# A change to a kernel

A Trainium2 kernel in raw Bass. Each change is traced through the code before it is run; then its result is given, and at the end why.

## The inputs

From the reference program:

~~~python
D_MODEL = 1024
BATCH = 1
SEQ = 512
DEPTH = 1
HEAD_DIM = 64
ATTN_HEADS = 8
ATTN_KV_HEADS = 2
ATTN_GROUP = ATTN_HEADS // ATTN_KV_HEADS
RET_HEADS = 8
ATTN_WIDTH = ATTN_HEADS * HEAD_DIM
KV_WIDTH = ATTN_KV_HEADS * HEAD_DIM
RET_WIDTH = RET_HEADS * HEAD_DIM
MIX_WIDTH = ATTN_WIDTH + RET_WIDTH
IN_PROJ = ATTN_WIDTH + 2 * KV_WIDTH + 4 * RET_WIDTH
WINDOW = 128
BLOCK = 128
RET_CHUNK = 128
ROPE_THETA = 10000.0
D_FF = -(-8 * D_MODEL // (3 * 256)) * 256
EPS = 1e-6
NEG_INF = -1e30
D_FF_2 = 2816
MLSTM_HEADS = 4
MLSTM_DQK = 128
MLSTM_DV = 256
MLSTM_CHUNK = 64
CONV_WIDTH = 4
FOX_HEADS = 16
FOX_DH = 64
FOX_BLOCK = 128
N_MOD = 9
MLSTM_QK = MLSTM_HEADS * MLSTM_DQK
MLSTM_V = MLSTM_HEADS * MLSTM_DV
FOX_W = FOX_HEADS * FOX_DH
MIX_SPLITS = (MLSTM_QK, MLSTM_QK, MLSTM_V, MLSTM_V, MLSTM_HEADS, MLSTM_HEADS, FOX_W, FOX_W, FOX_W, FOX_HEADS, D_MODEL, D_MODEL)
MIX_WIDTH_2 = 2 * MLSTM_QK + 2 * MLSTM_V + 2 * MLSTM_HEADS + 3 * FOX_W + FOX_HEADS + 2 * D_MODEL
def setup_inputs(seed=0):
    out = dict(first_inputs(seed))
    for name, value in second_inputs(seed + 1).items():
        if name != "x":
            out[name + "_2"] = value
    return out
def setup_inputs(seed=0):
    import zlib
    import numpy as np
    out = dict(_drawn_inputs(seed))
    spreads = {}
    factors = {'attn_norm_w': 2.814,
     'q_norm_w': 8.0,
     'k_norm_w': 8.0,
     'attn_sink': 8.0,
     'ret_norm_w': 6.735,
     'ffn_norm_w': 4.19,
     'b_ada_2': 4.579,
     'ffn1_norm_g_2': 8.0,
     'mix_norm_g_2': 8.0,
     'conv_b_2': 64.0,
     'mlstm_norm_g_2': 64.0,
     'fox_q_norm_g_2': 8.0,
     'fox_k_norm_g_2': 8.0,
     'ffn2_norm_g_2': 8.0,
     'conv_w_2': 8.0}
    for name, (base, spread) in spreads.items():
        noise = np.random.default_rng([zlib.crc32(name.encode()), seed]).standard_normal(out[name].shape)
        drawn = base * np.exp(spread * noise) if base else spread * noise
        out[name] = __import__('jax').numpy.asarray(drawn.astype(out[name].dtype))
    for name, factor in factors.items():
        out[name] = (out[name] * factor).astype(out[name].dtype)
    return out
~~~

## The kernel

This version passes the check below. Parts that the changes do not touch are left out, as marked.

~~~python
from contextlib import ExitStack
import numpy as np
import concourse.bass as bass
from concourse import mybir
F32 = mybir.dt.float32
F32R = mybir.dt.float32r
BF16 = mybir.dt.bfloat16
ALU = mybir.AluOpType
ACT = mybir.ActivationFunctionType
AX = mybir.AxisListType
P = 128
S = 512
D = 1024
KC = D // P
NB = S // P
DH = 64
# ... lines 17 to 19 left out
WC = KC * P
# ... lines 21 to 27 left out
DV = 256
# ... lines 29 to 35 left out
SLAB = {}
# ... lines 37 to 41 left out
    SLAB[_name], TILE[_name] = _n, _q
# ... lines 43 to 46 left out
for _name, _count in (("attn_norm", KC), ("ffn_norm", KC), ("ffn1_norm", KC), ("mix_norm", KC), ("ffn2_norm", KC),
# ... lines 48 to 50 left out
                      ("fox_q", FH // 2), ("fox_k", FH // 2), ("b_merge", 16), ("sel", MH), ("selp", FH // 2)):
# ... lines 52 to 54 left out
PRIMED = ("act_lo", "ada_acc", "evac0", "evac1", "f_qk", "m_conv", "m_nMd", "m_qk", "m_turned", "m_values",
          "m_weighted", "m_gated", "m_y", "mg", "mg_lo", "norm_sum", "probs_scaled", "rope_out", "row_split", "ssum",
          "w_lo", "x_lo", "y_lo", "yb_lo", "z_lo")
def build(nc, x_in, cols_in, const_in, rel_in, w_in, wd_in, ada_in, c_in, gates_in, out):
    ctx = ExitStack()
    with ctx:
        def sb(name, shape, dt=F32, scope=ctx):
            return scope.enter_context(nc.sbuf_tensor(name, shape, dt))
        sems = {}
        def sem(name):
            if name not in sems:
                sems[name] = ctx.enter_context(nc.semaphore(name))
            return sems[name]
        def primed(count):
            return count + 1
# ... lines 70 to 79 left out
        ident = sb("ident", [P, P])
        ones = sb("ones", [P, P])
        blk = sb("blk", [P, P])
        identb = sb("identb", [P, P], BF16)
        ge = sb("ge", [P, P])
        geb = sb("geb", [P, P], BF16)
        leb = sb("leb", [P, P], BF16)
        ssum = sb("ssum", [P, S])
        sqn = sb("sqn", [P, 2, S])
# ... lines 89 to 95 stand in the diff
        shs = sb("shs", [P, 3, KC, 2], F32R)
        fb = sb("fb", [P, 4])
        ffs = ExitStack()
        acth = sb("acth", [P, FC, S], F32R, ffs)
        actl = sb("actl", [P, FC, S], F32R, ffs)
        gsil = sb("gsil", [P, 2, S], F32, ffs)
        aprod = sb("aprod", [P, 2, S], F32, ffs)
        adaw = sb("adaw", [P, 2, D], F32, ffs)
        crow = sb("crow", [P, D], F32, ffs)
# ... lines 105 to 142 left out
        selp = sb("selp", [P, 2, P], F32R, mix)
        fsp = sb("fsp", [P, S], F32R, mix)
# ... lines 145 to 159 left out
        rden = sb("rden", [P, NB], F32, mls)
# ... lines 161 to 177 left out
        fox = ExitStack()
        fraw = sb("fraw", [P, 2, S], F32, fox)
        fsq = sb("fsq", [P, 2, S], F32, fox)
        frs = sb("frs", [P, 2, S], F32, fox)
        fq = sb("fq", [P, 2, S], F32, fox)
        fk = sb("fk", [P, 2, S], F32, fox)
        fvraw = sb("fvraw", [P, S], F32, fox)
        fv = sb("fv", [P, NB, P], F32, fox)
        fprob = sb("fprob", [P, 2, S], F32, fox)
        fpT = sb("fpT", [P, 2, S], F32, fox)
        ybh = sb("ybh", [P, KC, S], F32R, fox)
        ybl = sb("ybl", [P, KC, S], F32R, fox)
        fox.close()
# ... lines 191 to 195 left out
        mg = sb("mg", [P, 1, S], F32, mix)
        mix.close()
        bank = [ctx.enter_context(nc.psum_tensor(f"bank{i}", [P, S], F32)) for i in range(8)]
        proj = bank[0:2]
        def c1(name, i=0, rows=slice(0, P)):
            if isinstance(i, int):
                return col[rows, COL[name] + i:COL[name] + i + 1]
            return col[rows, bass.ds(i + COL[name], 1)]
# ... lines 204 to 211 stand in the diff
            return max(0, b - 1), min(NB - 1, b + 1)
        def halves(e):
            return slice(e * DH, e * DH + DH), slice(DH - e * DH, P - e * DH)
        def window(k):
            lo, hi = keys(k // 2)
            return (hi - lo + 1) * P
        SINK = 3 * P
        FIRST = {1: "ff0", 2: "ff1", 3: "mlstm", 4: "ff2"}
# ... lines 220 to 227 left out
        def _(sp):
# ... lines 229 to 236 left out
            def load_wide(i, per, n0, k):
                n = n0 - downs_before(n0) + k
                src = w_in[n] if i is None else w_in[bass.ds(i * per + n, 1)].rearrange("a p n -> (a p) n")
                load(n0 + k if i is None else i * per + (n0 + k), (n0 + k) % 2, src, WC)
# ... lines 241 to 253 left out
            def load_const(dst, at, n, name):
                sp.dma_start(dst[:], const_in[:, at:at + n]).then_inc(sem(name), 16)
# ... lines 256 to 308 left out
        def _(pool):
# ... lines 310 to 336 left out
            pool.wait_ge(sem("w_lo"), primed(SLAB["merge"] + 2))
# ... lines 338 to 342 left out
        def _(pe):
            def slab(n, s, b, uses, ih, il, chunks, first=True, last=True, ready=None, part=None):
                lo, hi = part or (0, len(chunks))
# ... lines 346 to 349 left out
                for j in range(lo, hi):
# ... lines 351 to 353 left out
                    W = slice(j * P, j * P + P)
                    for a, (w, v) in enumerate(((whi, ih), (whi, il), (wlo, ih))):
                        mm = nc.tensor.matmul(proj[b][:], w[:, s, W], v[:, k, :], start=first and j == 0 and a == 0,
# ... lines 357 to 359 left out
            def wide(name, i, per, s, ready=None, ih=xh, il=xl, part=None):
                slab(i * per + (SLAB[name] + s), s % 2, s % 2, i * (per // 2) + (TILE[name] + s) // 2, ih, il,
                     range(KC), ready=ready, part=part)
# ... lines 363 to 369 left out
            def unscaled(r, hi, lo, dst, at, j, done, rows=P):
                for k in range(KC):
# ... lines 372 to 383 left out
                    for a, (w, v) in enumerate(((hi, xh), (hi, xl), (lo, xh))):
                        mm = nc.tensor.matmul(dst, w(k), v[:, k, :], start=k == 0 and a == 0, stop=k == KC - 1 and a == 2,
# ... lines 386 to 401 left out
            def transpose_values(src, dst_bank, done):
                for b in range(NB):
                    tr = nc.tensor.transpose(dst_bank[:, b * P:(b + 1) * P], src[:, b * P:(b + 1) * P], ident[:])
                tr.then_inc(sem(done), 1)
            pe.wait_ge(sem("ones"), 1)
            def sums_and_turn(p):
# ... lines 408 to 411 left out
                for e in range(2):
                    H, O = halves(e)
# ... lines 414 to 423 left out
                    pe.wait_ge(sem("probs"), t * 8 + 2 * b)
# ... lines 425 to 441 left out
                    mm.then_inc(sem("scores"), 1)
            def win_turn(t, k):
                pe.wait_ge(sem("probs_scaled"), primed(t * 8 + (k + 1)))
                if k >= 2:
                    pe.wait_ge(sem("pT_copied"), t * 8 + (k - 1))
# ... lines 447 to 450 left out
                for j in range(window(k) // P):
                    tr = nc.tensor.transpose(bank[5 + k % 2][:, j * P:(j + 1) * P], prob[:, k % 2, j * P:(j + 1) * P], ident[:])
                tr.then_inc(sem("pT_ready"), 1)
            def win_values(t, b):
                lo, hi = keys(b)
                pe.wait_ge(sem("pT_copied"), t * 8 + (2 * b + 2))
# ... lines 457 to 461 left out
                for j in range(hi - lo + 1):
                    for e in range(2):
                        H = slice(e * DH, e * DH + DH)
                        mm = nc.tensor.matmul(bank[7][H, b * P:(b + 1) * P], vtok[:, lo + j, H], pT[:, e, j * P:(j + 1) * P],
                                              start=j == 0, stop=j == hi - lo, skip_group_check=True)
                mm.then_inc(sem("values"), 2)
# ... lines 468 to 471 left out
            def ret_keys_turn(t):
                pe.wait_ge(sem("rope_out"), primed(t * 2 + (QT + 2)))
                for b in range(NB):
                    tr = nc.tensor.transpose(bank[5][:, b * P:(b + 1) * P], rkf[:, b * P:(b + 1) * P], ident[:])
                tr.then_inc(sem("ret_kT"), 1)
            def ret_scores():
                for b in range(NB):
                    for e in range(2):
                        H, B = slice(e * DH, e * DH + DH), slice(b * P, (b + 1) * P)
                        mm = nc.tensor.matmul(bank[2 + e][:, B], rkf[H, B], rqf[H, B], start=True, stop=True, skip_group_check=True)
                        if b == NB - 1:
                            mm.then_inc(sem("ret_scores"), 1)
            def ret_states(t):
# ... lines 485 to 487 left out
                for e in range(2):
                    for b in range(NB):
                        mm = nc.tensor.matmul(kv[:, e, :, b], kz[:, b, e, :], rvtok[:, b, e * DH:e * DH + DH], start=True, stop=True,
                                              skip_group_check=True)
                mm.then_inc(sem("ret_kv"), 1)
            def ret_inner(t):
                pe.wait_ge(sem("ret_decayed"), t * 2 + 2)
                for b in range(NB):
                    for e in range(2):
                        H, B = slice(e * DH, e * DH + DH), slice(b * P, (b + 1) * P)
                        nc.tensor.matmul(bank[4][H, B], rvtok[:, b, H], prob[:, e, B], start=b == 0, stop=False, skip_group_check=True)
            def ret_cross(t):
# ... lines 500 to 502 left out
                for c in range(NB):
                    for e in range(2):
                        H, C = slice(e * DH, e * DH + DH), slice(c * P, (c + 1) * P)
                        at = 1 + e * NB * DH + c
                        mm = nc.tensor.matmul(bank[4][H, C], rst[:, at:at + NB * (DH - 1) + 1:NB], qx[:, e, C], start=False,
                                              stop=c == NB - 1, skip_group_check=True)
                mm.then_inc(sem("ret_values"), 1)
# ... lines 510 to 604 left out
            def mlstm_values(hd, b):
                pe.wait_ge(sem("m_weighted"), primed(hd * NB + (b + 1)))
                for c in range(b, NB):
                    mm = nc.tensor.matmul(bank[4 + c][:, 0:DV + 1], sT[:, b % 2, (c - b) * P:(c - b + 1) * P], mv[:, b, :],
                                          start=b == 0, stop=b == c, skip_group_check=True)
                mm.then_inc(sem("m_values"), 1)
            def mlstm_turn_back(hd):
                pe.wait_ge(sem("m_scaled"), hd * NB + NB)
                for j in range(2):
                    for c in range(NB):
                        tr = nc.tensor.transpose(bank[2 + j][:, c * P:(c + 1) * P], hm[:, c, j * P:(j + 1) * P], ident[:])
                    tr.then_inc(sem("m_back"), 1)
            def mlstm_head(hd, first=False):
                head = sel[:, bass.ds(hd, 1), :].rearrange("p a n -> p (a n)")
                for s in range(2, 5):
                    wide("mlstm", hd, 6, s)
# ... lines 621 to 624 left out
                wide("mlstm", hd, 6, 5, part=(0, KC // 2))
                if first:
                    pe.wait_ge(sem("frow"), 1)
                    for b in range(NB):
                        tr = nc.tensor.transpose(bank[6][:, b * 96:(b + 1) * 96], mf[:, b * P:(b + 1) * P], ident[0:96, 0:96])
                    tr.then_inc(sem("m_cols"), 1)
# ... lines 631 to 633 left out
                wide("mlstm", hd, 6, 5, part=(KC // 2, KC))
# ... lines 635 to 644 left out
                        mlstm_scores(hd, b + 2)
                wide("mlstm", hd, 6, 6)
                wide("mlstm", hd, 6, 7, part=(0, 6))
                mlstm_turn_back(hd)
                wide("mlstm", hd, 6, 7, part=(6, KC))
            slab(SLAB["mlstm"] + 1, 1, 1, (TILE["mlstm"] + 1) // 2, xh, xl, range(KC), ready=("x_lo", KC * 2))
            mlstm_head(0, first=True)
            with pe.Fori(0, MH - 1) as i:
                mlstm_head(i + 1)
# ... lines 654 to 691 stand in the diff
                for k in (s - 1, s):
                    pe.wait_ge(sem(f"evac{k % 2}"), primed(i * 3 + (TILE["fox"] + k) // 2 + 1))
            def fox_sums(s):
                for j, dst in enumerate((bank[4], proj[s % 2])):
                    for e in range(2):
                        O, R = halves(e) if j else (halves(e)[0],) * 2
                        nc.tensor.matmul(dst[O, :], blk[R, R], fsq[R, j, :], start=True, stop=True,
                                         skip_group_check=True).then_inc(sem("f_ss"), 1)
            def fox_turn_values(t, i, s):
                pe.wait_ge(sem(f"evac{s % 2}"), primed(i * 3 + (TILE["fox"] + s) // 2 + 1))
                transpose_values(fvraw, bank[4], "f_vT")
# ... lines 703 to 730 stand in the diff
                fox_values(t, NB - 1)
            wide("fox", 0, 6, 2, part=(0, 7))
            fox_squares(0, 1)
            fox_sums(1)
            wide("fox", 0, 6, 2, part=(7, KC))
            pe.wait_ge(sem("f_ln"), 1)
            wide("fox", 0, 6, 3, part=(0, 4))
# ... lines 738 to 743 stand in the diff
                    fox_pair(i, tt)
            fox_pair(FH // 4 - 1, 0)
            fox_pair(FH // 4 - 1, 1, more=False)
            wide("merge", 0, 4, 3, ih=ybh, il=ybl, ready=("yb_lo", 0))
            with pe.Fori(0, KC - 1) as m:
                wide("merge", m, 4, 4)
                wide("merge", m, 4, 5, ih=yah, il=yal)
                wide("merge", m, 4, 6)
                wide("merge", m, 4, 7, ih=ybh, il=ybl)
            with pe.Fori(0, N_OUT // 2) as i:
                for s in range(2):
                    wide("out2", i, 2, s, ih=mgh, il=mgl, ready=("mg_lo", 0))
# ... lines 756 to 758 left out
        def _(act):
            def split(i, per, n0, k, width):
                s = (n0 + k) % 2
                act.wait_ge(sem(f"raw_in{s}"), i * (8 * per) + ((n0 + k) // 2 * 16 + 16))
                if not isinstance(i, int) or i * per + n0 + k >= 2:
                    act.wait_ge(sem("mm_done"), i * per + (n0 + k - 1))
                nc.scalar.activation(whi[:, s, 0:width], raw[:, s, 0:width], ACT.Copy).then_inc(sem("w_hi"), 1)
            def width(name):
                return DC if name.startswith("down") else WC
            def steps(name, per, count, body, after=None, i0=0):
                def ahead_in(i, last):
                    def ahead(k):
                        if last and k >= per - 2:
                            if after:
                                split(0, 2, SLAB[after], k - (per - 2), width(after))
                        else:
                            split(i, per, SLAB[name] + i0 * per + 2, k, width(name))
# ... lines 776 to 785 left out
            def inverse_root(name, i, src, dst, width):
                nc.scalar.activation(dst, src, ACT.Ln, scale=1.0 / width, bias=epsc[:]).then_inc(sem(name + "_ln"), 1)
                act.wait_ge(sem(name + "_ln"), i + 1)
                nc.scalar.activation(dst, dst, ACT.Exp, scale=-0.5).then_inc(sem(name + "_rstd"), 1)
            def z_high(r, m, weight):
                nc.scalar.activation(chunk(xh, m), chunk(h, m), ACT.Identity, scale=weight(m)).then_inc(sem("z_hi"), 1)
            def norm(r, shift=None, splits={}):
                act.wait_ge(sem("norm_sum"), primed(r + 1))
                inverse_root("norm", r, bank[6][:], rstd[:], D)
                for c in range(KC):
# ... lines 796 to 800 left out
                    if shift is None:
                        nc.scalar.activation(xh[:, c, :], tmp[c % 3], ACT.Copy).then_inc(sem("x_hi"), 1)
                        continue
                    sh = modc[:, shift * KC + c:shift * KC + c + 1]
                    nc.scalar.activation(xh[:, c, :], tmp[c % 3], ACT.Identity, bias=sh).then_inc(sem("x_hi"), 1)
# ... lines 806 to 818 left out
            def first_norm():
                act.wait_ge(sem("norm_sum"), primed(1))
                nc.scalar.activation(ssum[:], bank[4][:], ACT.Copy).then_inc(sem("sumx"), 1)
                inverse_root("norm", 0, bank[4][:], rstd[:], D)
            def rope_tile(p):
                matmuls(p + 1)
                act.wait_ge(sem("rope_out"), primed(max(p - 1, 0)))
                for e in range(2):
                    H, O = halves(e)
# ... lines 828 to 831 left out
            def rope_roots(p):
                act.wait_ge(sem("rope_var"), p + 1)
                nc.scalar.activation(rr[:], rr[:], ACT.Ln, scale=1.0 / DH, bias=eps2[:]).then_inc(sem("rope_ln"), 1)
                act.wait_ge(sem("rope_ln"), p + 1)
                nc.scalar.activation(rr[:], rr[:], ACT.Exp, scale=-0.5).then_inc(sem("rope_rstd"), 1)
            def win_exps(t, k):
                e = k % 2
                act.wait_ge(sem("negmax"), t * 8 + (k + 1))
                if k >= 2:
                    act.wait_ge(sem("pT_ready"), t * 8 + (k - 1))
                st = stat[:, e, :]
                W = window(k)
                nc.scalar.activation(prob[:, e, 0:W + 1], bank[2 + e][:, SINK - W:SINK + 1], ACT.Exp, bias=st[:, 1:2],
                                     accum_out=st[:, 2:3]).then_inc(sem("probs"), 1)
            def win_copy(t, k):
                act.wait_ge(sem("pT_ready"), t * 8 + (k + 1))
                if k >= 2:
                    act.wait_ge(sem("values"), t * 8 + (k - 1))
                nc.scalar.activation(pT[:, k % 2, 0:window(k)], bank[5 + k % 2][:, 0:window(k)],
                                     ACT.Copy).then_inc(sem("pT_copied"), 1)
            def ret_bands(t):
                act.wait_ge(sem("decay_log"), t * 4 + 4)
                nc.scalar.activation(band[:], band[:], ACT.Exp).then_inc(sem("decay"), 1)
            def ret_query_decays(t):
                for d in range(2):
                    at = (t * 2 + d) * P
                    nc.scalar.activation(xi[:, at:at + P], rel[:, (2 + d) * P:(3 + d) * P], ACT.Exp,
                                         scale=lgp[:, d * 4 + t:d * 4 + t + 1]).then_inc(sem("ret_consts"), 1)
            def ret_key_decays():
                for d in range(2):
                    H = slice(d * DH, d * DH + DH)
                    nc.scalar.activation(zeta[:, d * RH:(d + 1) * RH], lg[:, d * RH:(d + 1) * RH], ACT.Exp,
                                         scale=rel[:, 4 * P + d:4 * P + d + 1]).then_inc(sem("ret_consts"), 1)
                    nc.scalar.activation(gam[H, :], lg[H, d * RH:(d + 1) * RH], ACT.Exp, scale=float(P)).then_inc(sem("ret_consts"), 1)
# ... lines 866 to 868 left out
            def mixing_step(t, more=True, tail=True):
# ... lines 870 to 883 left out
                act.wait_ge(sem("values"), t * 8 + 8)
                nc.scalar.activation(chunk(yh, t * 2), bank[7][:], ACT.Copy).then_inc(sem("y_hi"), 1)
                split(t, 4, n, 4, WC)
                act.wait_ge(sem("vT"), t + 2)
                nc.scalar.activation(rvtok[:].rearrange("p b n -> p (b n)"), bank[4][:], ACT.Copy).then_inc(sem("vtok"), 1)
# ... lines 889 to 958 left out
            def ff_first(run):
# ... lines 960 to 971 left out
                nc.scalar.activation(chunk(acth, 0), aprod[:, 0, :], ACT.Copy).then_inc(sem("act_hi"), 1)
# ... lines 973 to 976 left out
                nc.scalar.activation(chunk(acth, 1), aprod[:, 1, :], ACT.Copy).then_inc(sem("act_hi"), 1)
# ... lines 978 to 998 left out
            nc.scalar.activation(zg[:], zt[:], ACT.Identity, bias=fb[0:96, 2:3]).then_inc(sem("gates_out"), 1)
            nc.scalar.activation(zi[:], zt[64:64 + MH, :], ACT.Identity, bias=fb[64:64 + MH, 2:3]).then_inc(sem("gates_out"), 1)
            def conv_tile(hd, j, i, s):
                matmuls(i * 6 + (SLAB["mlstm"] + s + 1))
                act.wait_ge(sem("m_conv"), primed(hd * 2))
                nc.scalar.activation(qz[:, j, CONV - 1:], proj[j][:], ACT.Identity,
                                     bias=c1("b_mlstm", i * 6 + s)).then_inc(sem(f"evac{j}"), 1)
                split(i, 6, SLAB["mlstm"], s + 2, WC)
            def mlstm_weight(hd, b):
# ... lines 1008 to 1011 left out
                nc.scalar.activation(Dm[:, b % 2, 0:P], nMd[:, b * P:(b + 1) * P], ACT.Exp, bias=a).then_inc(sem("m_D"), 1)
            def mlstm_head(hd, more=True, first=False):
                n = SLAB["mlstm"]
                for j in range(2):
                    matmuls(hd * 6 + (n + j + 3))
                    act.wait_ge(sem("m_turned"), primed(hd * 2))
                    nc.scalar.activation(mvT[:, j, :], proj[j][:], ACT.Identity,
                                         bias=c1("b_mlstm", hd * 6 + (j + 2))).then_inc(sem(f"evac{j}"), 1)
                    split(hd, 6, n, j + 4, WC)
                if first:
                    act.wait_ge(sem("rows_clear"), 2)
                    act.wait_ge(sem("row_split"), primed(3))
                    for j in range(3):
                        nc.scalar.activation(msM[32 * j:32 * j + MH, :], gsp[0:MH, j, :], ACT.Copy).then_inc(sem("m_rows"), 1)
# ... lines 1026 to 1033 left out
                nc.scalar.activation(so[:, 0, :], proj[0][:], ACT.Identity,
                                     bias=c1("b_mlstm", hd * 6 + 4)).then_inc(sem("evac0"), 1)
                if not first:
                    split(hd, 6, n, 6, WC)
                for j in range(2):
                    act.wait_ge(sem("m_turned"), primed(hd * 2 + (j + 1)))
                    nc.scalar.activation(mv[:, :, j * P:(j + 1) * P], bank[2 + j][:].rearrange("p (b n) -> p b n", b=NB),
                                         ACT.Copy).then_inc(sem("m_v"), 1)
                if first:
                    act.wait_ge(sem("m_cols"), 1)
                    cols = bank[6][:, 0:NB * 96].rearrange("p (b n) -> p b n", b=NB)
                    nc.scalar.activation(acol[:].rearrange("p (b n) -> p b n", b=NB), cols[:, :, 64:64 + MH],
                                         ACT.Copy).then_inc(sem("m_acols"), 1)
# ... lines 1047 to 1050 left out
                nc.scalar.activation(nM[:], bank[4][:], ACT.Copy).then_inc(sem("m_nM"), 1)
# ... lines 1052 to 1058 left out
                nc.scalar.activation(so[:, 1, :], proj[1][:], ACT.Identity,
                                     bias=c1("b_mlstm", hd * 6 + 5)).then_inc(sem("evac1"), 1)
# ... lines 1061 to 1070 left out
                for c in range(NB):
                    spent = Dm[:, c // 2, c % 2 * DV:c % 2 * DV + DV]
                    nc.scalar.activation(spent, bank[4 + c][:, 0:DV], ACT.Square, scale=rden[:, c:c + 1],
# ... lines 1074 to 1076 left out
                if more:
                    conv_tile(hd + 1, 0, hd, 6)
                else:
                    fox_tile(0, 0, 0, 0)
                if more:
                    conv_tile(hd + 1, 1, hd, 7)
                else:
                    fox_tile(0, 0, 1, 1)
                for j in range(2):
                    act.wait_ge(sem("m_gated"), primed(hd * 2 + (j + 1)))
                    nc.scalar.activation(chunk(yah, hd * 2 + j), hn[:, j, :], ACT.Copy).then_inc(sem("m_yhi"), 1)
            def fox_tile(p, i, s, j, later=False):
                matmuls(i * 6 + (SLAB["fox"] + s + 1))
                act.wait_ge(sem("f_qk"), primed(p * 2))
                bias = c1("b_fox", i * 6 + s)
                if j:
                    for e in range(2):
                        H, O = halves(e)
                        nc.scalar.activation(fsq[O, 1, :], proj[s % 2][H, :], ACT.Square, bias=c1("b_fox", i * 6 + s, rows=H))
                else:
                    nc.scalar.activation(fsq[:, 0, :], proj[s % 2][:], ACT.Square, bias=bias)
                nc.scalar.activation(fraw[:, j, :], proj[s % 2][:], ACT.Identity, bias=bias).then_inc(sem(f"evac{s % 2}"), 1)
                if not later:
                    split(i, 6, SLAB["fox"], s + 2, WC)
            act.wait_ge(sem("pads"), 1)
            conv_tile(0, 1, 0, 1)
            act.wait_ge(sem("g_abs"), 1)
            nc.scalar.activation(zt[0:48, :], zt[0:48, :], ACT.Exp, scale=-1.0).then_inc(sem("g_exp"), 1)
            act.wait_ge(sem("g_exp"), 1)
            nc.scalar.activation(zt[0:48, :], zt[0:48, :], ACT.Ln, bias=ones[0:48, 0:1]).then_inc(sem("g_ln"), 1)
            mlstm_head(0, first=True)
            with act.Fori(0, MH - 2) as i:
                mlstm_head(i + 1)
# ... lines 1110 to 1121 stand in the diff
                act.wait_ge(sem("values"), t * 8 + (UA + k - 1))
                nc.scalar.activation(fpT[:, k % 2, 0:W], bank[5 + k % 2][:, 0:W], ACT.Copy).then_inc(sem("pT_copied"), 1)
            def fox_values(i, s):
                matmuls(i * 6 + (SLAB["fox"] + s + 1))
                nc.scalar.activation(fvraw[:], proj[s % 2][:], ACT.Identity,
                                     bias=c1("b_fox", i * 6 + s)).then_inc(sem(f"evac{s % 2}"), 1)
            def fox_log(p, s, j):
                act.wait_ge(sem("f_ss"), p * 4 + 4)
                nc.scalar.activation(frs[:, j, :], (bank[4], proj[s % 2])[j][:], ACT.Ln, scale=1.0 / DH,
                                     bias=epsc[:]).then_inc(sem("f_ln"), 1)
            def fox_root(p, j):
                act.wait_ge(sem("f_ln"), p * 2 + (2 - j))
                nc.scalar.activation(frs[:, j, :], frs[:, j, :], ACT.Exp, scale=-0.5).then_inc(sem("f_rstd"), 1)
            def merge_tile(j):
                matmuls(SLAB["merge"] + j + 1)
                if j == 1:
                    nc.scalar.activation(br[:, 0, :], proj[1][:], ACT.Copy).then_inc(sem("evac1"), 1)
# ... lines 1139 to 1186 stand in the diff
            fox_pair(FH // 4 - 1, 0)
            fox_pair(FH // 4 - 1, 1, more=False)
            def merge_high(m):
                act.wait_ge(sem("mg"), primed(m + 1))
                nc.scalar.activation(chunk(mgh, m), mg[:, 0, :], ACT.Copy).then_inc(sem("mg_hi"), 1)
            def merge_step(i, ahead):
                n = SLAB["merge"] + 4
                for j in range(2):
                    matmuls(i * 4 + (n + 2 * j + 1))
                    act.wait_ge(sem("evac1"), primed(i * 2 + (TILE["merge"] // 2 + j + 1)))
                    nc.scalar.activation(sg[:, j, :], proj[0][:], ACT.Sigmoid,
                                         bias=c1("b_merge", i * 2 + (j + 2))).then_inc(sem("evac0"), 1)
# ... lines 1199 to 1202 left out
            act.wait_ge(sem("evac0"), primed(TILE["merge"] // 2 + 2))
            for j in range(2):
                nc.scalar.activation(sg[:, j, :], sg[:, j, :], ACT.Sigmoid).then_inc(sem("mg_sig"), 1)
            matmuls(SLAB["merge"] + 4)
            split(0, 4, SLAB["merge"], 5, WC)
            merge_high(0)
            steps("merge", 4, KC - 1, merge_step, "out2", i0=1)
# ... lines 1210 to 1215 left out
        def _(dve):
# ... lines 1217 to 1219 left out
            def weight_low(i, per, n0, k):
                n = n0 + k
                dve.wait_ge(sem("w_lo"), primed(i * per + n))
                dve.wait_ge(sem("w_hi"), i * per + (n + 1))
                V.tensor_tensor(wlo[:, n % 2, 0:WC], raw[:, n % 2, 0:WC], whi[:, n % 2, 0:WC].bitcast(F32),
                                ALU.subtract).then_inc(sem("w_lo"), 1)
# ... lines 1226 to 1272 left out
            for e in range(2):
                H = slice(e * DH, e * DH + DH)
# ... lines 1275 to 1286 left out
            V.tensor_tensor(wlo[:, 1, 0:WC], raw[:, 1, 0:WC], whi[:, 1, 0:WC].bitcast(F32), ALU.subtract).then_inc(sem("w_lo"), 1)
# ... lines 1288 to 1299 left out
            def const_casts():
# ... lines 1301 to 1303 left out
                V.tensor_copy(leb[:], leconst[:]).then_inc(sem("const_ready"), 1)
# ... lines 1305 to 1333 left out
            def ret_turn_queries(t):
                dve.wait_ge(sem("rope_out"), primed(t * 2 + QT))
                dve.wait_ge(sem("evac0"), primed(t * 2 + (TILE["ret"] // 2 + 1)))
                for q in range(4):
                    R, O = slice(q * 32, q * 32 + 32), slice((q ^ 1) * 32, (q ^ 1) * 32 + 32)
# ... lines 1339 to 1356 left out
            def ret_queries(t):
                dve.wait_ge(sem("rope_out"), primed(t * 2 + (QT + 1)))
                for e in range(2):
                    H = slice(e * DH, e * DH + DH)
                    for d in range(2):
                        at = xi[:, bass.ds(t * (2 * P) + d * P, P)][H].unsqueeze(1).to_broadcast([DH, NB - 1, P])
                        C = slice((1 - d) * P, (NB - d) * P)
# ... lines 1364 to 1376 left out
            def ret_scans(t):
# ... lines 1378 to 1380 left out
                F, B = slice(0, DH), slice(DH, P)
# ... lines 1382 to 1387 left out
            def maxima(u, k, width, at=0):
                st = stat[:, k % 2, :]
                dve.wait_ge(sem("scores"), u + (k + 1))
                if not isinstance(u, int) or u + k > 0:
                    dve.wait_ge(sem("probs_scaled"), primed(u + (k - 1)))
                V.tensor_reduce(st[:, 0:1], bank[2 + k % 2][:, at:at + width], AX.X, ALU.max).then_inc(sem("rowmax"), 1)
                dve.wait_ge(sem("rowmax"), u + (k + 1))
                V.tensor_scalar(st[:, 1:2], st[:, 0:1], -1.0, None, ALU.mult).then_inc(sem("negmax"), 1)
# ... lines 1396 to 1401 left out
                dve.wait_ge(sem("probs"), t * 8 + (k + 1))
                V.reciprocal(st[:, 5:6], st[:, 2:3]).then_inc(sem("rden"), 1)
                dve.wait_ge(sem("rden"), t * 8 + (k + 1))
                V.tensor_scalar(prob[:, k % 2, 0:W], prob[:, k % 2, 0:W], st[:, 5:6], None,
                                ALU.mult).then_inc(sem("probs_scaled"), 1)
# ... lines 1407 to 1553 left out
            def ada_part(i, r0, s):
                dve.wait_ge(sem(f"ada_in{s % 2}"), i * 32 + ((r0 + s) // 2 * 16 + 16))
                W = adaw[:, s % 2, :]
# ... lines 1557 to 1569 left out
            def modulations(r0, r1, v0, v1):
                at = slice(3 * r0 * KC, 3 * r1 * KC)
# ... lines 1572 to 1681 left out
            def mlstm_head(hd, more=True):
# ... lines 1683 to 1686 left out
                for b in range(NB):
                    W = S - b * P
# ... lines 1689 to 1698 left out
                V.scalar_tensor_tensor(rden[:], den[:], -1.0, den[:], ALU.mult, ALU.max).then_inc(sem("m_den"), 1)
                dve.wait_ge(sem("m_den"), hd * (NB + 3) + (NB + 1))
                V.tensor_tensor(den[:], rden[:], emmc[:, bass.ds(hd * NB, NB)], ALU.max).then_inc(sem("m_den"), 1)
                dve.wait_ge(sem("m_den"), hd * (NB + 3) + (NB + 2))
                V.reciprocal(rden[:], den[:]).then_inc(sem("m_rden"), 1)
                dve.wait_ge(sem("m_rden"), hd + 1)
                dve.wait_ge(sem("m_rstd"), hd + 1)
                V.tensor_tensor(hsc[:], hrs[:], rden[:], ALU.mult).then_inc(sem("m_den"), 1)
# ... lines 1707 to 1709 left out
                if more:
# ... lines 1711 to 1717 left out
                if more:
# ... lines 1719 to 1723 left out
            convolve(0, 1)
            fg = cs[32:48, :]
            V.tensor_copy(fsp[32:48, :], fg).then_inc(sem("f_rows"), 1)
            V.tensor_copy(fsp[96:112, :], fg).then_inc(sem("f_rows"), 1)
            dve.wait_ge(sem("f_rows"), 1)
            for at in (0, 64):
                V.tensor_tensor(fsp[at:at + 16, :], fg, fsp[32:48, :].bitcast(F32), ALU.subtract).then_inc(sem("f_rows"), 1)
            with dve.Fori(0, MH - 1) as hd:
                mlstm_head(hd)
# ... lines 1733 to 1746 stand in the diff
                V.scalar_tensor_tensor((fq, fk)[j][:, par, :], fraw[:, j, :], c1(("fox_q", "fox_k")[j], p), frs[:, j, :], ALU.mult,
                                       ALU.mult).then_inc(sem("f_qk"), 1)
            def fox_selector(p, par):
                V.tensor_scalar(selp[:, par, :], ones[:], c1("selp", p), None, ALU.mult).then_inc(sem("f_sel"), 1)
# ... lines 1751 to 1786 stand in the diff
                    fox_pair(i, tt)
            fox_pair(FH // 4 - 1, 0)
            fox_pair(FH // 4 - 1, 1, more=False)
            def branch(m, j):
                matmuls(m * 4 + (SLAB["merge"] + 2 * j + 2))
                dve.wait_ge(sem("mg"), primed(m))
                dve.wait_ge(sem("evac0"), primed(m * 2 + (TILE["merge"] // 2 + j + 1)))
                V.tensor_tensor(br[:, j, :], proj[1][:], sg[:, j, :], ALU.mult).then_inc(sem("evac1"), 1)
            def merged(m):
                dve.wait_ge(sem("evac1"), primed(m * 2 + (TILE["merge"] // 2 + 2)))
# ... lines 1797 to 1800 left out
            dve.wait_ge(sem("evac1"), primed(TILE["merge"] // 2 + 1))
# ... lines 1802 to 1814 left out
def constants():
    p = np.arange(P)
    ident = np.eye(P, dtype=np.float32)
# ... lines 1818 to 1839 left out
def kernel(**inputs):
# ... lines 1841 to 1866 left out
    merge = [t for m in range(KC) for t in (gates[m], wa[m], gates[KC + m], wb[m])]
# ... lines 1868 to 1877 left out
    for at, c in gate_rows:
# ... lines 1879 to 1908 left out
~~~

## The check

Each version is built for the chip and then run in the instruction-level simulator with its race detector on. The run must end, and the outputs must be finite and agree with the reference within bounds. A version can fail by a data race, a semaphore race, a deadlock, NaN or inf, wrong values, a read of memory that it has not written, or a refusal by the build. The simulator fills memory that was never written with NaN and refuses most reads of bytes that still belong to an earlier tile.

## Change 1, to the kernel above

~~~diff
--- before.py
+++ after.py
@@ -89,7 +89,7 @@
         rstd = sb("rstd", [P, S])
         tmp = (sqn[:, 0, :], sqn[:, 1, :], ssum[:])
         gates_raw = sb("gates_raw", [P, KC * 96])
-        stat = sb("stat", [P, 2, 8])
+        stat = sb("stat", [P, 4, 8])
         lg = sb("lg", [P, 2 * RH])
         epsc = sb("epsc", [P, 1])
         eps2 = sb("eps2", [P, 1])
@@ -204,8 +204,9 @@
         def chunk(t, m):
             flat = t[:].rearrange("p c s -> p (c s)") if len(t.shape) == 3 else t
             return flat[:, m * S:m * S + S] if isinstance(m, int) else flat[:, bass.ds(m * S, S)]
-        BESIDE = (((0, 0, 6),), ((0, 6, 8), (1, 0, 5)), ((1, 5, 8), (2, 0, 3)), ((2, 3, 8),))
-        LAST_BESIDE = (((1, 0, 5),), ((1, 5, 8), (2, 0, 2)), ((2, 2, 6),), ((2, 6, 8),))
+        LAST_BESIDE = {1: ((1, 0, 7),), 2: ((1, 7, 8), (2, 0, 5)), 3: ((2, 5, 8),)}
+        def block_at(b):
+            return slice(P, 3 * P) if b == 1 else slice(0, (b + 1) * P)
         RET_BESIDE = (((0, 0, 8),), ((1, 0, 6),), ((1, 6, 8), (2, 0, 4)), ((2, 4, 8),))
         QT = 1 + AH // 2
         def keys(b):
@@ -654,38 +655,42 @@
             UA = AH * NB
             def fox_scores(t, tt, b, beside=lambda: None):
                 W = (b + 1) * P
-                pe.wait_ge(sem("probs"), t * 8 + (UA + 2 * b))
+                C = block_at(b)
+                pe.wait_ge(sem("probs"), t * 8 + (UA + (2 * b if b > 1 else 0)))
                 if b == 0:
                     pe.wait_ge(sem("f_qk"), primed(t * 2 + 2))
                     pe.wait_ge(sem("f_sel"), t + 1)
                 for e in range(2):
                     H = slice(e * DH, e * DH + DH)
-                    nc.tensor.matmul(bank[2 + e][:, 0:W], fq[H, tt, b * P:W], fk[H, tt, 0:W], start=True, stop=False,
+                    nc.tensor.matmul(bank[2 + e][:, C], fq[H, tt, b * P:W], fk[H, tt, 0:W], start=True, stop=False,
                                      skip_group_check=True)
                 for e in range(2):
                     H = slice(e * DH, e * DH + DH)
-                    nc.tensor.matmul(bank[2 + e][:, 0:W], selp[H, tt, :], fsp[H, 0:W], start=False, stop=False,
+                    nc.tensor.matmul(bank[2 + e][:, C], selp[H, tt, :], fsp[H, 0:W], start=False, stop=False,
                                      skip_group_check=True)
                 beside()
                 for e in range(2):
-                    nc.tensor.matmul(bank[2 + e][:, W - P:W], identb[:], leb[:], start=False, stop=True,
+                    nc.tensor.matmul(bank[2 + e][:, C.stop - P:C.stop], identb[:], leb[:], start=False, stop=True,
                                      skip_group_check=True).then_inc(sem("scores"), 1)
             def fox_turn(t, k):
                 b = k // 2
+                at = block_at(b).start
                 pe.wait_ge(sem("probs_scaled"), primed(t * 8 + (UA + k + 1)))
-                pe.wait_ge(sem("pT_copied"), t * 8 + (UA + k - 1))
+                pe.wait_ge(sem("pT_copied"), t * 8 + (UA + (k - 1 if b > 1 else 0)))
                 for j in range(b + 1):
-                    tr = nc.tensor.transpose(bank[5 + k % 2][:, j * P:(j + 1) * P], fprob[:, k % 2, j * P:(j + 1) * P], ident[:])
+                    C = slice(at + j * P, at + (j + 1) * P)
+                    tr = nc.tensor.transpose(bank[5 + k % 2][:, C], fprob[:, k % 2, C], ident[:])
                 tr.then_inc(sem("pT_ready"), 1)
             def fox_values(t, b):
-                pe.wait_ge(sem("pT_copied"), t * 8 + (UA + 2 * b + 2))
+                at = block_at(b).start
+                pe.wait_ge(sem("pT_copied"), t * 8 + (UA + max(4, 2 * b + 2)))
                 if b == 0:
                     pe.wait_ge(sem("f_v"), t + 1)
                     pe.wait_ge(sem("yb_lo"), primed(t))
                 for j in range(b + 1):
                     for e in range(2):
                         H = slice(e * DH, e * DH + DH)
-                        mm = nc.tensor.matmul(bank[7][H, b * P:(b + 1) * P], fv[:, j, H], fpT[:, e, j * P:(j + 1) * P],
+                        mm = nc.tensor.matmul(bank[7][H, b * P:(b + 1) * P], fv[:, j, H], fpT[:, e, at + j * P:at + (j + 1) * P],
                                               start=j == 0, stop=j == b, skip_group_check=True)
                 mm.then_inc(sem("values"), 2)
             def fox_squares(i, s):
@@ -703,28 +708,33 @@
             def fox_pair(i, tt, more=True):
                 t = i * 2 + tt
                 s = 3 * tt + 4
-                for b in range(NB):
+                for b in range(1, NB):
+                    if b == 1:
+                        fox_turn(t, 0)
+                        fox_turn(t, 1)
                     fox_turn(t, 2 * b)
                     fox_turn(t, 2 * b + 1)
-                    if b == 0:
+                    if b == 1:
                         fox_turn_values(t, i, s - 2)
-                        fox_scores(t, tt, 1)
-                    elif b + 1 < NB:
-                        if more and b == 2:
+                        fox_scores(t, tt, 2)
+                    elif b == 2:
+                        if more:
                             fox_squares(i, s)
-                        fox_scores(t, tt, b + 1, beside=lambda: fox_values(t, b - 1))
+                        fox_scores(t, tt, 3, beside=lambda: (fox_values(t, 0), fox_values(t, 1)))
+                        if more:
+                            fox_sums(s)
                     else:
-                        fox_values(t, NB - 2)
+                        fox_values(t, 2)
                         if more:
                             fox_scores(t + 1, 1 - tt, 0)
-                    if more and b == 2:
-                        fox_sums(s)
-                    for j, lo, hi in BESIDE[b] if more else LAST_BESIDE[b]:
-                        if more:
-                            if (j, lo) == (2, 0):
-                                pe.wait_ge(sem("f_ln"), t * 2 + 3)
-                            wide("fox", i, 6, s + j, part=(lo, hi))
-                        elif j == 1:
+                            fox_scores(t + 1, 1 - tt, 1)
+                    if more:
+                        if b == 3:
+                            pe.wait_ge(sem("f_ln"), t * 2 + 3)
+                        wide("fox", i, 6, s + b - 1)
+                        continue
+                    for j, lo, hi in LAST_BESIDE[b]:
+                        if j == 1:
                             wide("merge", 0, 4, 1, ih=yah, il=yal, ready=("m_y", 0), part=(lo, hi))
                         else:
                             wide("merge", 0, 4, 2, part=(lo, hi))
@@ -738,6 +748,7 @@
             pe.wait_ge(sem("f_rows"), 4)
             pe.wait_ge(sem("m_gated"), primed(MH * 2))
             fox_scores(0, 0, 0)
+            fox_scores(0, 0, 1)
             wide("fox", 0, 6, 3, part=(4, KC))
             with pe.Fori(0, FH // 4 - 1) as i:
                 for tt in range(2):
@@ -1110,12 +1121,16 @@
             mlstm_head(MH - 1, more=False)
             UA = AH * NB
             def fox_exps(t, k):
-                W = (k // 2 + 1) * P
+                C = block_at(k // 2)
                 act.wait_ge(sem("negmax"), t * 8 + (UA + k + 1))
-                act.wait_ge(sem("pT_ready"), t * 8 + (UA + k - 1))
-                st = stat[:, k % 2, :]
-                nc.scalar.activation(fprob[:, k % 2, 0:W], bank[2 + k % 2][:, 0:W], ACT.Exp, bias=st[:, 1:2],
+                act.wait_ge(sem("pT_ready"), t * 8 + (UA + (k - 1 if k > 3 else 0)))
+                st = stat[:, k if k < 4 else k % 2, :]
+                nc.scalar.activation(fprob[:, k % 2, C], bank[2 + k % 2][:, C], ACT.Exp, bias=st[:, 1:2],
                                      accum_out=st[:, 2:3]).then_inc(sem("probs"), 1)
+            def fox_copy_two(t, e):
+                act.wait_ge(sem("pT_ready"), t * 8 + (UA + 4))
+                act.wait_ge(sem("values"), t * 8 + UA)
+                nc.scalar.activation(fpT[:, e, 0:3 * P], bank[5 + e][:, 0:3 * P], ACT.Copy).then_inc(sem("pT_copied"), 2)
             def fox_copy(t, k):
                 W = (k // 2 + 1) * P
                 act.wait_ge(sem("pT_ready"), t * 8 + (UA + k + 1))
@@ -1139,48 +1154,54 @@
                 else:
                     nc.scalar.activation(sg[:, j // 2, :], proj[0][:], ACT.Identity,
                                          bias=c1("b_merge", j // 2)).then_inc(sem("evac0"), 1)
-                if j > 0:
-                    split(0, 4, SLAB["merge"], j + 2, WC)
+                split(0, 4, SLAB["merge"], j + 2, WC)
             def fox_pair(i, tt, more=True):
                 t = i * 2 + tt
                 s = 3 * tt + 4
-                for b in range(NB):
-                    fox_copy(t, 2 * b)
-                    fox_copy(t, 2 * b + 1)
-                    if b == 0:
-                        act.wait_ge(sem("f_vT"), t + 1)
-                        nc.scalar.activation(fv[:].rearrange("p b n -> p (b n)"), bank[4][:], ACT.Copy).then_inc(sem("f_v"), 1)
-                    if b + 1 < NB:
-                        fox_exps(t, 2 * b + 2)
-                        if more and b == 2:
-                            fox_log(t + 1, s, 1)
-                        fox_exps(t, 2 * b + 3)
-                    if more and b < 2:
-                        fox_tile(t + 1, i, s - 1 + b, b, later=b == 0)
-                    if more and b == 2:
-                        fox_log(t + 1, s, 0)
-                        fox_root(t + 1, 1)
-                        fox_root(t + 1, 0)
-                        split(i, 6, SLAB["fox"], s + 3, WC)
-                        fox_values(i, s + 1)
-                    if not more and b != 2:
-                        merge_tile((0, 1, 1, 2)[b])
+                for e in range(2):
+                    fox_copy_two(t, e)
+                act.wait_ge(sem("f_vT"), t + 1)
+                nc.scalar.activation(fv[:].rearrange("p b n -> p (b n)"), bank[4][:], ACT.Copy).then_inc(sem("f_v"), 1)
                 if more:
-                    fox_exps(t + 1, 0)
-                    fox_exps(t + 1, 1)
+                    fox_tile(t + 1, i, s - 1, 0, later=True)
+                else:
+                    merge_tile(0)
+                for k in (4, 5):
+                    fox_exps(t, k)
+                if more:
+                    split(i, 6, SLAB["fox"], s + 1, WC)
+                    fox_tile(t + 1, i, s, 1)
+                else:
+                    merge_tile(1)
+                for k in (4, 5):
+                    fox_copy(t, k)
+                fox_exps(t, 6)
+                if more:
+                    fox_log(t + 1, s, 1)
+                fox_exps(t, 7)
+                if more:
+                    fox_log(t + 1, s, 0)
+                    fox_root(t + 1, 1)
+                    fox_root(t + 1, 0)
+                    split(i, 6, SLAB["fox"], s + 3, WC)
+                    fox_values(i, s + 1)
+                for k in (6, 7):
+                    fox_copy(t, k)
+                if more:
+                    for k in range(4):
+                        fox_exps(t + 1, k)
+                else:
+                    merge_tile(2)
                 act.wait_ge(sem("values"), t * 8 + (UA + 8))
                 nc.scalar.activation(chunk(ybh, t), bank[7][:], ACT.Copy).then_inc(sem("yb_hi"), 1)
-                if more:
-                    split(i, 6, SLAB["fox"], s + 4, WC)
             for j in (1, 0):
                 fox_log(0, 1, j)
             for j in (1, 0):
                 fox_root(0, j)
             fox_values(0, 2)
             split(0, 6, SLAB["fox"], 4, WC)
-            fox_exps(0, 0)
-            fox_exps(0, 1)
-            split(0, 6, SLAB["fox"], 5, WC)
+            for k in range(4):
+                fox_exps(0, k)
             with act.Fori(0, FH // 4 - 1) as i:
                 for tt in range(2):
                     fox_pair(i, tt)
@@ -1733,14 +1754,19 @@
             mlstm_head(MH - 1, more=False)
             UA = AH * NB
             def fox_maxima(t, k):
-                maxima(t * 8 + UA, k, (k // 2 + 1) * P)
+                st = stat[:, k if k < 4 else k % 2, :]
+                dve.wait_ge(sem("scores"), t * 8 + (UA + (k + 1 if k > 3 else 4)))
+                dve.wait_ge(sem("probs_scaled"), primed(t * 8 + (UA + (k - 1 if k > 3 else 0))))
+                V.tensor_reduce(st[:, 0:1], bank[2 + k % 2][:, block_at(k // 2)], AX.X, ALU.max).then_inc(sem("rowmax"), 1)
+                dve.wait_ge(sem("rowmax"), t * 8 + (UA + k + 1))
+                V.tensor_scalar(st[:, 1:2], st[:, 0:1], -1.0, None, ALU.mult).then_inc(sem("negmax"), 1)
             def fox_scale(t, k):
-                st = stat[:, k % 2, :]
-                W = (k // 2 + 1) * P
+                st = stat[:, k if k < 4 else k % 2, :]
+                C = block_at(k // 2)
                 dve.wait_ge(sem("probs"), t * 8 + (UA + k + 1))
                 V.reciprocal(st[:, 5:6], st[:, 2:3]).then_inc(sem("rden"), 1)
                 dve.wait_ge(sem("rden"), t * 8 + (UA + k + 1))
-                V.tensor_scalar(fprob[:, k % 2, 0:W], fprob[:, k % 2, 0:W], st[:, 5:6], None,
+                V.tensor_scalar(fprob[:, k % 2, C], fprob[:, k % 2, C], st[:, 5:6], None,
                                 ALU.mult).then_inc(sem("probs_scaled"), 1)
             def fox_normed(p, par, j):
                 dve.wait_ge(sem("f_rstd"), p * 2 + (2 - j))
@@ -1751,36 +1777,37 @@
             def fox_pair(i, tt, more=True):
                 t = i * 2 + tt
                 s = SLAB["fox"] + 3 * tt + 4
-                for b in range(NB):
-                    if b > 0:
-                        fox_scale(t, 2 * b)
-                        fox_scale(t, 2 * b + 1)
-                    if more and b == 2:
-                        weight_low(i, 6, s, 2)
-                        fox_selector(t + 1, 1 - tt)
-                    if b + 1 < NB:
-                        fox_maxima(t, 2 * b + 2)
-                        fox_maxima(t, 2 * b + 3)
-                    if more and b == 0:
-                        weight_low(i, 6, s, 1)
+                for k in (4, 5):
+                    fox_maxima(t, k)
+                for k in (4, 5):
+                    fox_scale(t, k)
+                if more:
+                    weight_low(i, 6, s, 1)
+                    fox_selector(t + 1, 1 - tt)
+                for k in (6, 7):
+                    fox_maxima(t, k)
+                if more:
+                    weight_low(i, 6, s, 2)
+                for k in (6, 7):
+                    fox_scale(t, k)
                 if more:
                     for j in (1, 0):
                         fox_normed(t + 1, 1 - tt, j)
                     weight_low(i, 6, s, 3)
-                    fox_maxima(t + 1, 0)
-                    fox_maxima(t + 1, 1)
-                    fox_scale(t + 1, 0)
-                    fox_scale(t + 1, 1)
+                    for k in range(4):
+                        fox_maxima(t + 1, k)
+                    for k in range(4):
+                        fox_scale(t + 1, k)
                 dve.wait_ge(sem("yb_hi"), t + 1)
                 V.tensor_tensor(chunk(ybl, t), bank[7][:], chunk(ybh, t).bitcast(F32), ALU.subtract).then_inc(sem("yb_lo"), 1)
             dve.wait_ge(sem("q_scale"), 2)
             fox_selector(0, 0)
             for j in (1, 0):
                 fox_normed(0, 0, j)
-            for k in range(2):
+            for k in range(4):
                 fox_maxima(0, k)
             weight_low(0, 6, SLAB["fox"], 4)
-            for k in range(2):
+            for k in range(4):
                 fox_scale(0, k)
             with dve.Fori(0, FH // 4 - 1) as i:
                 for tt in range(2):
~~~

### Trace

**Step 1. The hunks in order.**
- `stat` grows from 2 to 4 rows of 8 words, 64 bytes per partition.
- `BESIDE` goes, `LAST_BESIDE` becomes a dict, and `block_at` is new. Block 0 takes columns 0:128, block 1 128:384, block 2 0:384, block 3 0:512.
- PE `fox_scores`, `fox_turn`, `fox_values`: banks 2/3, 5/6 and 7, with new thresholds on `probs` and `pT_copied`.
- PE `fox_pair` and prologue: blocks 0 and 1 go together, and the fox slabs in `fox_pair` go whole.
- ACT `fox_exps`, `fox_copy_two`, `merge_tile`, `fox_pair`: the splits move.
- DVE `fox_maxima`, `fox_scale`, `fox_pair`: four maxima, then four scales.

**Step 2. Do blocks 0 and 1 spoil each other in banks 2/3?** PE issues all of block 0's matmuls, the `identb`/`leb` one included, before block 1's `start=True`. The Trainium skill's PSUM page says such a start clears bits over the whole bank but leaves data. Block 0 gets no later accumulation, so its data stands. Block 1 is W=256 into 128:384. The diagonal term goes to `C.stop - P` = 256:384, whose bits block 1's own start set. Legal and right.

**Step 3. Can the first read meet PE's writes?** `scores` rises twice per block. Maxima k<4 wait for UA+4, so both blocks are in. For k=4 the wait is +5: bank 2 is finished while PE may still write bank 3. PE's block 2 waits `probs` +4, block 3 +6, and the next t's blocks 0 and 1 wait for all eight of t. `probs` k follows `negmax` k, so DVE has finished too.

**Step 4. Can ACT and DVE read one bank together?** After `negmax` 1, `fox_exps(t,0)` reads bank 2 columns 0:128. DVE goes on to k=1 (bank 3), then k=2, which reads bank 2 128:384. The wait before it is `probs_scaled` at t*8+UA, already met, so nothing orders it after exp 0. The same holds for k=3 and exp 1 on bank 3. The PSUM page counts read against read in one bank and quadrant as a collision on the chip. Both only read, so no value depends on the order. Whether the check's detector reports two reads is not settled by any printed line. DVE has k=1's reduction, a wait and a multiply between, so actual overlap with the short exp 0 is not certain either. This stays an open risk.

**Step 5. `stat` rows.** k=0..3 use rows 0..3; k=4 and 6 row 0; k=5 and 7 row 1. Maxima 4 wait `probs_scaled` +3, so scale 0 and exp 0 are past. Maxima 6 wait +5, so scale 4 is past. The next t's k<4 wait for all eight. Rows 2 and 3 get column 0 from the reduction, column 1 from the multiply, column 2 from `accum_out` and column 5 from the reciprocal, each before its read.

**Step 6. `fprob`, `fpT`, banks 5/6.** Exps 0..3 wait `pT_ready` for all earlier transposes. Exp 4 waits +3, which is transpose k=2, the last reader of `fprob` half 0; exp 5 waits +4. Turns 0..3 wait for all earlier copies and fill 0:384 exactly. `fox_copy_two` waits `pT_ready` +4, so PE has left both banks, and `values` t*8+UA frees `fpT`. It adds 2 each, 4 in all. Turn 4 waits +3, which the counts 2 and 4 meet only after both copies. Values 0 and 1 wait 4, values 2 waits 6, values 3 waits 8. `fox_copy(4)` waits `values` +3, reached only at 4, after values 1. Values 1 reads `fpT` 128:384, matching the copy.

**Step 7. Middle trip for deadlock (tt=0, s=4).**
- PE: turns 0–3, value turn, scores 2, slab 4, turns 4–5, squares, scores 3 with values 0 and 1, sums, slab 5, turns 6–7, values 2, scores of t+1, `f_ln`, slab 6, values 3.
- ACT: both copies, `fv`, tile 3, exps 4–5, split 5, tile 4 with split 6, copies 4–5, exp 6, log, exp 7, log, roots, split 7, values 5, copies 6–7, four exps, `yb_hi`.
- DVE: maxima and scales 4–5, low 5, selector, maxima 6–7, low 6, scales 6–7, normed, low 7, maxima and scales of t+1, `yb_lo`.

Tile 4 needs slab 4, issued before turns 4–5. Copy 4 needs values 1, which needs `pT_copied` 4, `f_v` and the previous `yb_lo`, all earlier. Low 6 needs split 6, before exp 6. Slab 5 needs low 5, which needs scales 4–5, so exps 4–5; ACT runs those before split 5. Split 7 needs slab 5, with no later ACT work behind it. Scores of t+1 need normed, after the roots. `yb_hi` needs values 3, which needs copies 6–7. No cycle.

**Step 8. Banks 4 and proj.** Sums into bank 4 follow values 0, whose `f_v` wait proves the copy out of bank 4. Sums into proj 0 follow the `evac` waits in `fox_squares`. Slab 6 into proj 0 follows `f_ln` t*2+3, the j=1 log that reads proj. Bank 7 is guarded by `yb_lo`.

**Step 9. Slab counts.** Splits run 4 in the prologue, then 5, 6, 7, then 8, 9, 10, then 11, which is the next i's 5. DVE lows are 4, then s+1, s+2, s+3, in the same order. The old split `s + 4` is gone; split `s + 1` and the unconditional one in `merge_tile(0)` replace it, so merge 2 is still split once.

**Step 10. Last pair (t=7).** `merge_tile(1)` precedes copies 4–5. It needs merge slab 1, ended after scores 3 and values 0–1. Those need exps 4–5 and `pT_copied` 4, both earlier on ACT, and not copy 4. Merge 2's first part needs split 2 and `evac0` from `merge_tile(0)`. Its rest follows values 2, which needs copies 4–5. `merge_tile(2)` comes after copies 6–7. The low part of merge 2 sits in left-out pool lines, whose printed wait of merge+2 is still reached by DVE. It ends.

**Step 11. Prologue.** Exps 0–3 need four maxima, which need both score blocks, gated by `m_gated` as block 0 was. Slab 4's low follows split 4. Nothing waits on split 5 before the first pair.

**Step 12. Weighing.** Counts, slots and banks close. The riskiest new access is turns 0–3 sharing a bank before one copy, closed by `pT_ready` at UA+4. The one thing left open is step 4's pair of unordered reads of one bank, a possible report and not a certain one. The forecast is a pass, with a bank-conflict report as the main alternative.

Verdict before the run: it passes the check (chance of passing: 69 in 100).

### Result

The version failed with a data race.

~~~text
PsumBankConflict: PSUM bank conflict (core 0): DVE READ(bank2) and the earlier Activation READ(bank2) both use PSUM bank 2, partitions 0-31, and nothing orders them: the earlier instruction is Activation instruction #626 and engine DVE is only synchronized with Activation instructions through #623.
Prior Instruction I-6543 : ACT Activation wait:S[pT_ready]>=32 out=[dt.float32@fprob_set:[[1024, 128], [1, 128]], dt.float32@stat_set+2:[[32, 128], [1, 1]]] in=[dt.float32@bank2_set:[[512, 128], [1, 128]], dt.float32@stat_set+1:[[32, 128], [1, 1]], 1, 0] func=ActivationFunctionType.Exp  update:S[probs]++1
Current Instruction I-9184 : DVE TensorReduce wait:S[probs_scaled]>=33 out=[dt.float32@stat_set+16:[[32, 128], [1, 1]]] in=[dt.float32@bank2_set+128:[[512, 128], [1, 256]]] op=AluOpType.max axis=AxisListType.X  update:S[rowmax]++1
~~~

## Trying a fix

Step 4 found it: DVE I-9184 is `fox_maxima(0, 2)` (`stat_set+16` is row 2), its `probs_scaled` wait of 33 already met; ACT I-6543 is `fox_exps(0, 0)`, both reading bank 2. Maxima 2 and 3 must wait for `probs` of exps 0 and 1.

~~~diff
--- before.py
+++ after.py
@@ -1758,4 +1758,6 @@
                 dve.wait_ge(sem("scores"), t * 8 + (UA + (k + 1 if k > 3 else 4)))
                 dve.wait_ge(sem("probs_scaled"), primed(t * 8 + (UA + (k - 1 if k > 3 else 0))))
+                if k in (2, 3):
+                    dve.wait_ge(sem("probs"), t * 8 + (UA + k - 1))
                 V.tensor_reduce(st[:, 0:1], bank[2 + k % 2][:, block_at(k // 2)], AX.X, ALU.max).then_inc(sem("rowmax"), 1)
                 dve.wait_ge(sem("rowmax"), t * 8 + (UA + k + 1))
~~~

Maxima 2 now follows exp 0 on bank 2, and maxima 3 follows exp 1 on bank 3. Those exps need only `negmax` 1 and 2, raised before the new waits, and transposes already issued, so no cycle forms. ACT raises `probs` in order, so later increments are safe. Blocks 2 and 3 were already ordered through `probs_scaled`. The remaining risk is a hidden second fault in the reordered slabs or last pair, outweighed by counts that close. Chance of passing: 84 in 100.

The patched version passed the check.

The pass confirms that exp 0 ahead of maximum 2 removes the report; the same wait for bank 3 was not tested alone, and nothing was run on a chip. The patch cures the fault and keeps the paired blocks. It gives up the overlap of maximum 2 with exp 0 and of maximum 3 with exps 0 and 1; maximum 2 on bank 2 may still run beside exp 1 on bank 3. Prologue and loop both call `fox_maxima`, so the printed code shows no other place to mend.

## Why change 1 failed

The rule is on the Trainium skill's PSUM page: two engines in one bank and quadrant at the same time collide, reads and disjoint columns included, and colliding readers mostly get wrong data. A chip is exposed if the reads overlap in time.

Before the change, `maxima` waited for `primed(u + (k - 1))`, so scale k-2, and hence exp k-2, had finished before the bank was read again.

The trace in hindsight. Step 4 reached the exact pair but kept it only as an open risk. "Both only read, so no value depends on the order" is false on the chip: the PSUM page says colliding readers mostly get wrong data and names ScalarE-read with VectorE-read. "Whether the check's detector reports two reads is not settled" was true of the lines printed before the run; the result settles it. Doubt about actual overlap in time was beside the point, since a race detector asks for an order, and the printed waits showed none.

Step 12 then ranked this certain lack of order as "a possible report". Its statement "Counts, slots and banks close" is wrong for banks 2 and 3, and its choice of turns 0–3 as "the riskiest new access" passed over step 4's pair. Step 3 asked about reads against PE's writes, not about reads against reads. The counts of steps 5 and 6 hold, and the patched version no longer has step 4's gap.

To carry over. When a change packs two blocks into one PSUM bank and loosens the waits between them, check every pair of accesses that two different engines, TensorE included, make to one quadrant of that bank for an order, reads against reads and disjoint columns included.
